# A change to a kernel

A Trainium2 kernel in raw Bass. Each change is traced through the code before it is run; then its result is given, and at the end why.

## The inputs

From the reference program:

~~~python
D_MODEL = 1024
BATCH = 1
SEQ = 1024
DEPTH = 1
PLE_DIM = 256
C_RW = D_MODEL // 2
RW_HEAD = 64
RW_HEADS = C_RW // RW_HEAD
DECAY_LORA = 64
AAA_LORA = 64
GATE_LORA = 128
RW_COLS = 3 * C_RW + 2 * DECAY_LORA + 2 * AAA_LORA + GATE_LORA
RW_GN_EPS = RW_HEAD * 1e-5
C_DA = D_MODEL - C_RW
DA_HEADS = 4
DA_V_DIM = C_DA // DA_HEADS
DA_QK_DIM = DA_V_DIM // 2
DA_COLS = 3 * C_DA
IN_COLS = RW_COLS + DA_COLS
D_MIX = C_RW + C_DA
Q_BLOCK = 128
N_EXPERTS = 32
TOP_K = 4
D_FF = D_MODEL
SWIGLU_ALPHA = 1.702
SWIGLU_LIMIT = 7.0
EXPERT_BLOCK = 128
NORM_EPS = 1e-6
kernel_name = "hybrid_rwkv7_diffattn_moe_encoder"
~~~

The reference program's inputs, by name, type and shape:

~~~text
x: float32 [1, 1024, 1024]
p: float32 [1, 1, 1024, 256]
norm_mix_g: float32 [1, 1024]
w_in: float32 [1, 1024, 3456]
rw_mu: float32 [1, 1920]
rw_w0: float32 [1, 2, 512]
rw_w2: float32 [1, 2, 64, 512]
rw_a0: float32 [1, 2, 512]
rw_a2: float32 [1, 2, 64, 512]
rw_g2: float32 [1, 128, 512]
rw_k_k: float32 [1, 512]
rw_k_a: float32 [1, 512]
rw_r_k: float32 [1, 8, 64]
rw_ln_g: float32 [1, 8, 64]
rw_ln_b: float32 [1, 8, 64]
da_q_norm_g: float32 [1, 64]
da_k_norm_g: float32 [1, 64]
da_lq1: float32 [1, 64]
da_lk1: float32 [1, 64]
da_lq2: float32 [1, 64]
da_lk2: float32 [1, 64]
da_subln_g: float32 [1, 128]
w_out: float32 [1, 1024, 1024]
norm_ffn_g: float32 [1, 1024]
w_router: float32 [1, 1024, 32]
b_router: float32 [1, 32]
w1: float32 [1, 32, 1024, 2048]
b1: float32 [1, 32, 2048]
w2: float32 [1, 32, 1024, 1024]
b2: float32 [1, 32, 1024]
w_ple: float32 [1, 256, 1024]
ple_norm_g: float32 [1, 1024]
w_ple_gate: float32 [1, 1024, 1024]
~~~

## The kernel

This version passes the check below. Parts that the changes do not touch are left out, as marked.

~~~python
import math
from contextlib import ExitStack
import concourse.bass as bass
from concourse import mybir
from concourse.alu_op_type import AluOpType as ALU
F32 = mybir.dt.float32
F32R = mybir.dt.float32r
BF16 = mybir.dt.bfloat16
U32 = mybir.dt.uint32
I32 = mybir.dt.int32
ACT = mybir.ActivationFunctionType
AX = mybir.AxisListType
P = 128
T, D = 1024, 1024
NT = T // P
ND = D // P
HALF = 512
C_RW = D // 2
RW_TILES = C_RW // P
HEAD = 64
# ... lines 21 to 28 left out
EXPERTS, TOP_K, D_FF = 32, 4, D
PLE = 256
BLOCKS = (T * TOP_K + EXPERTS * P) // P
ROWS = (BLOCKS + T // P) * P
# ... lines 33 to 36 left out
def row(ap, i, n=1):
    return ap[bass.ds(i, n)]
# ... lines 39 to 45 left out
    def __init__(self, eng, sem, steps, i=0, base=0):
        self.eng, self.sem, self.steps, self.i, self.base, self.at = eng, sem, steps, i, base, 0
# ... lines 48 to 52 left out
def constants(nc, k):
    with nc.semaphore("const_made") as made, nc.Block() as block:
# ... lines 55 to 108 left out
def normed_columns(nc, k, x, gain, u_high, u_rest):
    with ExitStack() as ctx:
        sb = lambda name, shape, dt=F32: ctx.enter_context(nc.sbuf_tensor(name, shape, dt))
        sem = lambda name: ctx.enter_context(nc.semaphore(name))
# ... lines 113 to 118 left out
        ps = [ctx.enter_context(nc.psum_tensor(f"tp{s}", [P, D], F32)) for s in range(2)]
# ... lines 120 to 125 left out
        V = Steps("xn0 xn1 out0 out1 rest0 rest1")
# ... lines 127 to 182 left out
def project_in(nc, k, u_high, u_rest, w_in, zT):
    R = 3
    STEPS = IN_TILES // R
    with ExitStack() as ctx:
        sb = lambda name, shape, dt=F32: ctx.enter_context(nc.sbuf_tensor(name, shape, dt))
        sem = lambda name: ctx.enter_context(nc.semaphore(name))
# ... lines 189 to 192 left out
        ps = [ctx.enter_context(nc.psum_tensor(f"zp{s}", [P, T], F32)) for s in range(R)]
        w_loaded = [sem(f"w_loaded{s}") for s in range(R)]
        z_stored = [sem(f"z_stored{s}") for s in range(R)]
        multiplied = [sem(f"multiplied{s}") for s in range(R)]
        copied = [sem(f"copied{s}") for s in range(R)]
        high_made = [sem(f"winh_made{s}") for s in range(R)]
        rest_made = [sem(f"winr_made{s}") for s in range(R)]
        block = ctx.enter_context(nc.Block())
        w_view = w_in.rearrange("(kt p) n -> p kt n", p=P)
        flat = lambda t: t[:].rearrange("p n m -> p (n m)")
        @block.sync
        def _(sp):
            for s in range(R):
                sp.dma_start(w[s][:], w_view[:, :, s * P:(s + 1) * P]).then_inc(w_loaded[s], 16)
            with sp.Fori(1, STEPS) as j:
                for s in range(R):
                    first = sp.snap(j * R * P + s * P)
                    sp.wait_ge(rest_made[s], j)
                    sp.dma_start(w[s][:], w_view[:, :, bass.ds(first, P)]).then_inc(w_loaded[s], 16)
        @block.gpsimd
        def _(pool):
            with pool.Fori(0, STEPS) as j:
                for s in range(R):
                    pool.wait_ge(copied[s], j * 2 + 2)
                    pool.dma_start(row(zT, j * R * P + s * P, P), z[s][:]).then_inc(z_stored[s], 16)
# ... lines 218 to 251 left out
        def _(act):
            def split(s, j):
# ... lines 254 to 256 left out
                nc.scalar.copy(flat(w_high[s]), flat(w[s])).then_inc(high_made[s], 1)
# ... lines 258 to 267 left out
def rwkv_prepare(nc, k, zT, mu, w0, w2, a0, a2, k_k, k_a, r_k, ops, vals, bonus, gate_in, end_decay):
    with ExitStack() as ctx:
        sb = lambda name, shape, dt=F32: ctx.enter_context(nc.sbuf_tensor(name, shape, dt))
        sem = lambda name: ctx.enter_context(nc.semaphore(name))
# ... lines 272 to 300 left out
        edge, acts, dves, pes = sem("edge"), sem("acts"), sem("dves"), sem("pes")
        stored = [sem(f"stored{d}") for d in range(2)]
        pools = sem("pools")
        kept, cut, passed = sem("kept"), sem("decay_cut"), sem("w_passed")
# ... lines 305 to 307 left out
        V = Steps("mk rk kkr sq mr rr scan0 exc0 scan1 tot1 exc1 inc1 m0 kd0 m1 kd1 kkinv wide mv rv kk "
                  "r0 k0 a0 q1 r1 k1 a1 b0 b1 bv")
# ... lines 310 to 315 left out
        def _(sp):
# ... lines 317 to 329 left out
            def store(c, here):
                for d in range(2):
                    sp.wait_ge(dves, V(f"b{d}", c) + V0.n)
                    sp.dma_start(row(ops[d], here, P), res[d][:]).then_inc(stored[d], 16)
                    sp.wait_ge(cut, c * 2 + 2)
                    sp.dma_start(row(end_decay[d], here, P), dec[d][:]).then_inc(stored[d], 16)
                sp.dma_start(row(vals, here, P), rkv[2][:]).then_inc(kept, 16)
                sp.wait_ge(dves, V("bv", c) + V0.n)
                sp.dma_start(row(bonus, here, P), bon[:]).then_inc(kept, 16)
            with sp.Fori(0, RW_TILES - 1) as c:
                here, first = sp.snap(c * P), sp.snap(c * P + P)
                sources = [row(zT[i * C_RW:(i + 1) * C_RW], first, P) for i in range(3)]
                sp.wait_ge(dves, V("rv", c) + V0.n)
# ... lines 343 to 349 left out
        def _(pool):
# ... lines 351 to 357 left out
            pool.wait_ge(acts, A0("sig"))
            pool.dma_start(gate_in, low[2][:, 1:T + 1]).then_inc(low_stored, 16)
            pool.wait_ge(low_stored, 16)
            with pool.Fori(0, RW_TILES) as c:
# ... lines 362 to 364 left out
                pool.sem_inc(passed, 1)
# ... lines 366 to 368 left out
                pool.sem_inc(passed, 1)
# ... lines 370 to 372 left out
                pool.sem_inc(passed, 1)
                for d in range(2):
                    line(f"bb{d}", tt(rate[d][:], kk[:], rate[d][:], ALU.mult))
                for d in range(2):
                    pool.wait_ge(acts, A(f"dc{d}", c) + A0.n)
                    pool.sem_inc(passed, 1)
# ... lines 379 to 386 left out
        def _(dve):
# ... lines 388 to 396 left out
            with dve.Fori(0, RW_TILES) as c:
# ... lines 398 to 438 left out
                for d in range(2):
                    dve.wait_ge(stored[d], c * 32)
# ... lines 441 to 451 left out
                dve.wait_ge(pes, M("bonus", c))
                line("bv", mul(bon[:], psD[:], v[:]))
        @block.scalar
        def _(act):
# ... lines 456 to 459 left out
            with act.Fori(0, RW_TILES) as c:
                act.wait_ge(edge, 2)
                act.wait_ge(pes, M.n * c)
                for d in range(2):
                    half = slice(d * LORA, (d + 1) * LORA)
                    act.dma_start(lw_w[d][half, :], w2[d][:, bass.ds(c * P, P)]).then_inc(lora_loaded, 16)
                    act.dma_start(lw_w[2 + d][half, :], a2[d][:, bass.ds(c * P, P)]).then_inc(lora_loaded, 16)
# ... lines 467 to 477 left out
                for d in range(2):
                    act.wait_ge(dves, vdone("exc0" if d == 0 else "inc1"))
                    act.wait_ge(stored[d], c * 32)
# ... lines 481 to 514 left out
def rwkv_scan(nc, k, ops, vals, end_decay, y, yb=None):
    PAIRS = T // P
    UNITS = RW_TILES * PAIRS
    with ExitStack() as ctx:
        sb = lambda name, shape, dt=F32: ctx.enter_context(nc.sbuf_tensor(name, shape, dt))
        sem = lambda name: ctx.enter_context(nc.semaphore(name))
        dirs, slots = range(2), range(2)
# ... lines 522 to 534 left out
        U = lambda name: sb(name, [P, 4, P])
        E0, X0, X1, X2, X3, X4 = (U(f"X_{n}") for n in "e01234")
        D0, N1, N2, D1, E1, D2, E2, D3, Z1, Z2, T3, T4 = (U(f"N_{n}") for n in range(12))
# ... lines 538 to 543 stand in the diff
        loaded = [sem(f"unit_loaded{s}") for s in slots]
        slot_free = [sem(f"slot_free{s}") for s in slots]
        y_stored = [sem(f"y_stored{s}") for s in slots]
# ... lines 547 to 552 stand in the diff
        rest_act, rest_dve, rest_pe = sem("rest_act"), sem("rest_dve"), sem("rest_pe")
        SA = Steps("ta0 tv0 b00 b01 ta1 tv1 b10 b11")
        SV = Steps("kj0 kj1 bj0 bj1 e0")
# ... lines 556 to 560 left out
        RV = Steps("mt rt00 rt01 rt10 rt11 mid0 mid1 y0 y1 end0 end1")
        RP = Steps("ua mt yr rt mid0 mid1 end0 end1 y0 y1")
        by_unit = lambda ps, d: ps[:, d * 2 * P:(d + 1) * 2 * P].rearrange("p (h k e) -> p h k e", h=2, k=2)
        quad = lambda ps: ps[:].rearrange("p (u n) -> p u n", u=4)
        four = lambda m: m.unsqueeze(1).to_broadcast([P, 4, P])
# ... lines 566 to 575 left out
        def _(sp):
            with sp.Fori(0, RW_TILES) as c:
                with sp.Fori(0, PAIRS // 2) as j:
                    for s in slots:
# ... lines 580 to 583 left out
                        for d in dirs:
# ... lines 585 to 587 left out
                            for h in range(2):
                                rows = slice(h * HEAD, (h + 1) * HEAD)
                                sp.dma_start(byhead[s][d][rows, 2 * h:2 * h + 2, :],
                                             row(ops[d, h * HEAD:], chan, HEAD)[:, 0:2, tok]).then_inc(loaded[s], 16)
                            sp.dma_start(vc[s][d][:], row(vals, chan, P)[:, tok]).then_inc(loaded[s], 16)
                            sp.dma_start(ended[s][d][:],
                                         row(end_decay[d], chan, P)[:, bass.ds(ch0[d], 2)]).then_inc(loaded[s], 16)
        @block.gpsimd
        def _(pool):
# ... lines 597 to 607 left out
            def front(s, i, nth):
                pool.wait_ge(loaded[s], nth * 160 + 160)
                pool.sem_inc(passed, 1)
# ... lines 611 to 614 left out
                pool.wait_ge(kept, i + 1)
                pool.wait_ge(start_pe, SP("bj1", i))
                pool.sem_inc(slot_free[s], 1)
# ... lines 618 to 623 stand in the diff
                    pool.dma_start(row(y[d], t0, P)[:, bass.ds(c * P, P)], yo[s][:, d, :]).then_inc(y_stored[s], 16)
                pool.wait_ge(y_stored[s], nth * 32 + 32)
                pool.sem_inc(yo_free, 1)
# ... lines 627 to 646 left out
        def _(act):
            if yb is not None:
                act.dma_start(yb.rearrange("(n p) d -> p n d", p=P),
# ... lines 650 to 699 left out
        def _(dve):
# ... lines 701 to 715 left out
            def body(s, i, front, rest, more):
                line, r = Line(dve, front_dve, FV, i), 1 - s
                after = Line(dve, rest_dve, RV, i - 1)
                def added(name, out, ps, x):
# ... lines 720 to 731 left out
                if rest:
                    dve.wait_ge(rest_pe, RP("mt", i - 1))
# ... lines 734 to 771 left out
            for d in dirs:
                nc.vector.memset(st[d][0][:], 0.0).then_inc(cleared, 1)
            rounds(dve, start, body)
        @block.tensor
        def _(pe):
            mm = lambda out, lhsT, rhs, start=True, stop=True: nc.tensor.matmul(
                out, lhsT, rhs, start=start, stop=stop)
            flat = lambda t: t.rearrange("p h e -> p (h e)")
            of = lambda t: (lambda u: t[:, u, :])
            def each(ps, lhsT, rhs, width=P):
                for u in range(4):
                    last = mm(pb[ps][:, u * width:(u + 1) * width], lhsT(u), rhs(u))
                return last
            def turned(ps, src):
                for u in range(4):
                    last = nc.tensor.transpose(pb[ps][:, u * P:(u + 1) * P], src(u), k.ident[:])
                return last
            sp = lambda instruction: instruction.then_inc(start_pe, 1)
            def transposes(d, s):
                for n, src in enumerate((opt[s][d][:, 0, :], opt[s][d][:, 2, :], opt[s][d][:, 3, :], vc[s][d][:])):
                    last = nc.tensor.transpose(pb[7 - 2 * d][:, n * P:(n + 1) * P], src, k.ident[:])
                sp(last)
            def chunk_matrix(at, s):
                ps, n, d = ((6, 3, 0), (4, 3, 1), (2, 2, 0), (7, 2, 1))[at]
                sp(mm(pb[ps][:], opt[s][d][:, n, :], byhead[s][d][:].rearrange("p m i -> p (m i)")))
            def body(s, i, front, rest, more):
# ... lines 798 to 801 left out
                rv = lambda name: pe.wait_ge(rest_dve, RV(name, i - 1))
                fp = lambda instruction: instruction.then_inc(front_pe, 1)
                rp = lambda instruction: instruction.then_inc(rest_pe, 1)
                def state(ps, n):
                    for d in dirs:
                        c = n if d == 0 else 1 - n
# ... lines 808 to 815 stand in the diff
                    if front:
                        pe.wait_ge(start_dve, SV("kj0", i))
                    rp(each(6, of(X5[r]), lambda u: xa[r][:, u // 2, u % 2, :, :].rearrange("p k e -> p (k e)")))
# ... lines 819 to 823 left out
                if rest:
# ... lines 825 to 827 left out
                    for d in dirs:
                        last = mm(pb[7][:, d * 2 * P:(d + 1) * 2 * P], flat(ua[:, d, 1, :, :]), bk[r][:, d, :, 0, :])
                    rp(last)
                    for u in range(4):
                        d, h = u // 2, u % 2
                        mm(pb[5][:, u * P:(u + 1) * P], bj[r][:, d, 2 * h + 1, :], ua[:, d, :, h, :], True, False)
                        last = mm(pb[5][:, u * P:u * P + HEAD], kj[r][:, d, 2 * h + 1, :],
                                  vt[r][:, d, h * HEAD:(h + 1) * HEAD], False, True)
                    rp(last)
# ... lines 837 to 848 left out
                if rest:
                    ra("ya1")
# ... lines 851 to 857 stand in the diff
                if front:
                    fa("e2")
# ... lines 860 to 862 left out
                if rest:
                    rv("mid1")
# ... lines 865 to 869 left out
                if rest:
                    for d in dirs:
                        out = pb[6][:, d * P:(d + 1) * P]
                        mm(out, rt[d][d][:], st[d][0][:], True, False)
                        rp(mm(out, rt[d][1 - d][:], st[d][1][:], False, True))
# ... lines 875 to 924 left out
QK = E_DA // 2
def differential_attention(nc, k, zT, q_gain, k_gain, lq1, lk1, lq2, lk2, sub_gain, oT):
    QT = NT
    with ExitStack() as ctx:
        sb = lambda name, shape, dt=F32: ctx.enter_context(nc.sbuf_tensor(name, shape, dt))
        sem = lambda name: ctx.enter_context(nc.semaphore(name))
# ... lines 931 to 954 left out
        ps = [ctx.enter_context(nc.psum_tensor(f"sp{m}", [P, T], F32)) for m in maps]
# ... lines 956 to 958 left out
        acts, dves, pes, kept = sem("a_acts"), sem("a_dves"), sem("a_pes"), sem("a_kept")
# ... lines 960 to 966 left out
        V = Steps("sqq sqk ir bq q0 q1 kn " + names((3, "oc"), (1, "rs f a1"), (0, "s0 n0 s1 n1")) + " orc on")
# ... lines 968 to 972 left out
        def _(sp):
            with nc.allow_non_contiguous_dma(reason="gains as columns"):
                for m in maps:
                    rows = slice(m * QK, (m + 1) * QK)
                    sp.dma_start(gains[rows, 0:1], q_gain.rearrange("(p o) -> p o", o=1)).then_inc(par, 16)
                    sp.dma_start(gains[rows, 1:2], k_gain.rearrange("(p o) -> p o", o=1)).then_inc(par, 16)
# ... lines 979 to 992 left out
        def _(pool):
# ... lines 994 to 996 left out
            with pool.Fori(0, DA_HEADS) as h:
                pool.wait_ge(acts, A0.n + A("oT1", h))
                pool.dma_start(row(oT, h * P + C_RW, P), oc[:]).then_inc(kept, 16)
            pool.wait_ge(kept, 16 * DA_HEADS)
        @block.vector
        def _(dve):
# ... lines 1003 to 1015 left out
            with dve.Fori(0, DA_HEADS) as h:
# ... lines 1017 to 1021 left out
                flat = lambda t: t[:].rearrange("p a t m -> p (a t m)")
# ... lines 1023 to 1025 left out
                for m in maps:
                    rows = slice(m * QK, (m + 1) * QK)
# ... lines 1028 to 1065 left out
        def _(act):
# ... lines 1067 to 1072 left out
            with act.Fori(0, DA_HEADS) as h:
# ... lines 1074 to 1109 left out
                act.wait_ge(pes, M("oT", h))
# ... lines 1111 to 1115 left out
        def _(pe):
            with pe.Fori(0, DA_HEADS) as h:
# ... lines 1118 to 1141 left out
                for i in range(ROUNDS):
# ... lines 1143 to 1149 left out
                    if 0 <= t < QT:
# ... lines 1151 to 1153 left out
                        for n in range(NT):
                            last = nc.tensor.transpose(tp[:, n * P:(n + 1) * P], at[:, n * P:(n + 1) * P], k.ident[:])
# ... lines 1156 to 1163 left out
                                                    start=(n == 0), stop=(n == NT - 1))
                        last.then_inc(pes, 1)
                pe.wait_ge(dves, vdone("on"))
# ... lines 1167 to 1173 stand in the diff
        slots = range(2)
        yf = [sb(f"yf{s}", [P, NT, P]) for s in slots]
        yb = [sb(f"yb{s}", [P, NT, P]) for s in slots]
# ... lines 1177 to 1184 left out
        gp = [ctx.enter_context(nc.psum_tensor(f"ggp{s}", [P, T], F32)) for s in slots]
        once, y_loaded = sem("once"), [sem(f"y_in{s}") for s in slots]
        o_stored = [sem(f"o_out{s}") for s in slots]
        acts, dves, pes = sem("g_acts"), sem("g_dves"), sem("g_pes")
        A = Steps("root0 root1")
        V = Steps(" ".join(f"sum{s} mean{s} meand{s} cent{s} sq{s} var{s} inv{s} norm{s} aff{s} bon{s} gate{s}" for s in slots))
        M = Steps("gate0 turn0 gate1 turn1")
        LOOPS = RW_TILES // 2
        block = ctx.enter_context(nc.Block())
        @block.sync
        def _(sp):
            with nc.allow_non_contiguous_dma(reason="gains as columns"):
                sp.dma_start(gains[:, 0, :], ln_g.rearrange("(n p) -> p n", p=P)).then_inc(once, 16)
                sp.dma_start(gains[:, 1, :], ln_b.rearrange("(n p) -> p n", p=P)).then_inc(once, 16)
            sp.dma_start(g2s[:], g2).then_inc(once, 16)
            sp.dma_start(gin[:], gate_in).then_inc(once, 16)
            for c in range(RW_TILES):
# ... lines 1202 to 1205 left out
                for d, t in ((0, yf), (1, yb)):
                    sp.dma_start(t[s][:], y[d][:, chan].rearrange("(n p) c -> p n c", p=P)).then_inc(y_loaded[s], 16)
                sp.dma_start(bv[s][:], bonus[chan, :]).then_inc(y_loaded[s], 16)
        @block.gpsimd
        def _(pool):
            for c in range(RW_TILES):
                s = c % 2
                pool.wait_ge(dves, V(f"gate{s}", c // 2))
                pool.dma_start(oT[c * P:(c + 1) * P, :], oc[s][:]).then_inc(o_stored[s], 16)
            for s in slots:
# ... lines 1216 to 1221 stand in the diff
                    act.wait_ge(dves, V(f"var{s}", j))
                    line(f"root{s}", nc.scalar.activation(stat[:, 2, :], stat[:, 1, :], ACT.Sqrt,
                                                          bias=k.eps[:, 2:3], scale=1.0 / HEAD))
        @block.vector
        def _(dve):
            dve.wait_ge(once, 64)
            with dve.Fori(0, LOOPS) as j:
                line = Line(dve, dves, V, j)
                for s in slots:
                    heads = lambda t: t[:].rearrange("p n (h e) -> p (n h) e", e=HEAD)
                    wide = lambda i: stat[:, i, :].unsqueeze(2).to_broadcast([P, NT * 2, HEAD])
                    col = lambda i: gains[:, i, bass.ds(j * 2 + s, 1)]
                    flat = lambda t: t[:].rearrange("p n c -> p (n c)")
                    dve.wait_ge(y_loaded[s], j * 48 + 48)
                    line(f"sum{s}", nc.vector.tensor_tensor(flat(yf[s]), flat(yf[s]), flat(yb[s]), ALU.add))
                    line(f"mean{s}", nc.vector.tensor_reduce(stat[:, 0, :], heads(yf[s]), AX.X, ALU.add))
                    line(f"meand{s}", nc.vector.tensor_scalar(stat[:, 0, :], stat[:, 0, :], 1.0 / HEAD, None, ALU.mult))
                    line(f"cent{s}", nc.vector.tensor_tensor(heads(yc), heads(yf[s]), wide(0), ALU.subtract))
                    line(f"sq{s}", nc.vector.tensor_tensor(flat(yb[s]), flat(yc), flat(yc), ALU.mult))
                    line(f"var{s}", nc.vector.tensor_reduce(stat[:, 1, :], heads(yb[s]), AX.X, ALU.add))
# ... lines 1242 to 1246 left out
                    line(f"aff{s}", nc.vector.tensor_scalar(oc[s][:], tp[s][:], col(0), col(1), ALU.mult, ALU.add))
                    line(f"bon{s}", nc.vector.tensor_tensor(oc[s][:], oc[s][:], bv[s][:], ALU.add))
                    line(f"gate{s}", nc.vector.tensor_tensor(oc[s][:], oc[s][:], gp[s][:], ALU.mult))
        @block.tensor
        def _(pe):
            pe.wait_ge(once, 64)
            for c in range(RW_TILES):
# ... lines 1254 to 1256 left out
                for h in range(2):
                    last = nc.tensor.matmul(gp[s][:, h * HALF:(h + 1) * HALF], g2s[:, c * P:(c + 1) * P],
                                            gin[:, h * HALF:(h + 1) * HALF], start=True, stop=True)
                last.then_inc(pes, 1)
                pe.wait_ge(dves, V(f"norm{s}", j))
# ... lines 1262 to 1273 stand in the diff
        expert = sb("expert", [P, EXPERTS], I32)
        expertf = sb("expertf", [P, EXPERTS])
        ot = [sb(f"ot{s}", [P, ND, P]) for s in slots]
        xt = [sb(f"xin{s}", [P, D]) for s in slots]
        ht = [sb(f"ht{s}", [P, D]) for s in slots]
        mt = [sb(f"mtok{s}", [P, D]) for s in slots]
        mT = [sb(f"mT{s}", [P, ND, P]) for s in slots]
        carrier = sb("rcarrier", [P, 1])
        sq = sb("hsq", [P, D])
        st = [sb(f"hst{s}", [P, 2]) for s in slots]
# ... lines 1284 to 1291 left out
        once, made = sem("r_once"), sem("r_made")
        loaded = [sem(f"r_loaded{s}") for s in slots]
        stored = [sem(f"r_stored{s}") for s in slots]
        acts, dves, pes = sem("r_acts"), sem("r_dves"), sem("r_pes")
        V0 = Steps("expertf")
        A = Steps(" ".join(f"sq{s} root{s} mTa{s} mTb{s} exp{s}" for s in slots))
        V = Steps(" ".join(f"h{s} inv{s} m{s} logit{s} max{s} idx{s} idf{s} neg{s} hot0{s} hot1{s} hot2{s} hot3{s} "
                           f"inve{s} gate{s}" for s in slots))
        M = Steps(" ".join(f"turn{s} logit{s}" for s in slots))
        mixed = sem("r_mixed")
        LOOPS = NT // 2
        block = ctx.enter_context(nc.Block())
        oT_v = oT.rearrange("(n p) t -> p n t", p=P)
        @block.sync
        def _(sp):
# ... lines 1307 to 1313 stand in the diff
                    sp.wait_ge(stored[s], j * 32)
                    sp.dma_start(ot[s][:], oT_v[:, :, bass.ds(first, P)]).then_inc(loaded[s], 16)
                    sp.dma_start(xt[s][:], row(x, first, P)).then_inc(loaded[s], 16)
        @block.gpsimd
        def _(pool):
            pool.iota(expert[:], [[1, EXPERTS]], base=0, channel_multiplier=0).then_inc(made, 1)
            with pool.Fori(0, LOOPS) as j:
                for s in slots:
                    first = j * 2 * P + s * P
                    pool.wait_ge(dves, V0.n + V(f"m{s}", j))
                    pool.dma_start(row(h1, first, P), ht[s][:]).then_inc(stored[s], 16)
                    pool.dma_start(row(m, first, P), mt[s][:]).then_inc(stored[s], 16)
            for s in slots:
                pool.wait_ge(stored[s], 32 * LOOPS)
        @block.scalar
        def _(act):
            with act.Fori(0, LOOPS) as j:
                line = Line(act, acts, A, j)
                vdone = lambda name: V0.n + V(name, j)
                for s in slots:
                    act.wait_ge(dves, vdone(f"h{s}"))
                    line(f"sq{s}", nc.scalar.activation(sq[:], ht[s][:], ACT.Square, accum_out=st[s][:, 0:1]))
                    line(f"root{s}", nc.scalar.activation(st[s][:, 1:2], st[s][:, 0:1], ACT.Sqrt,
# ... lines 1337 to 1345 left out
        @block.vector
        def _(dve):
# ... lines 1348 to 1354 stand in the diff
                    tile = bass.ds(j * 2 + s, 1)
                    dve.wait_ge(mixed, j * 2 + s + 1)
                    dve.wait_ge(loaded[s], j * 32 + 32)
                    line(f"h{s}", nc.vector.tensor_tensor(ht[s][:], hp[s][:], xt[s][:], ALU.add))
                    dve.wait_ge(acts, A(f"root{s}", j))
                    line(f"inv{s}", nc.vector.reciprocal(st[s][:, 0:1], st[s][:, 1:2]))
                    line(f"m{s}", nc.vector.scalar_tensor_tensor(out=mt[s][:], in0=ht[s][:], scalar=st[s][:, 0:1],
                                                                 in1=gb[:], op0=ALU.mult, op1=ALU.mult))
                    dve.wait_ge(pes, M(f"logit{s}", j))
                    line(f"logit{s}", nc.vector.tensor_tensor(lg[s][:], lp[s][:, 0:EXPERTS], br[:], ALU.add))
# ... lines 1365 to 1370 left out
                    for q in range(TOP_K):
                        line(f"hot{q}{s}", nc.vector.tensor_scalar(
                            chosen[:, tile, q, :].rearrange("p a e -> p (a e)"), expertf[:], ixf[s][:, q:q + 1],
                            None, ALU.is_equal))
                    dve.wait_ge(acts, A(f"exp{s}", j))
                    line(f"inve{s}", nc.vector.reciprocal(ixf[s][:, 6:7], ixf[s][:, 6:7]))
                    line(f"gate{s}", nc.vector.tensor_scalar(
# ... lines 1378 to 1384 stand in the diff
                    for n in range(ND):
                        last = nc.tensor.matmul(hp[s][:, h * HALF:(h + 1) * HALF], ot[s][:, n, :],
                                                wo[:, n, h * HALF:(h + 1) * HALF], start=(n == 0), stop=(n == ND - 1))
                last.then_inc(mixed, 1)
            def route(s, j):
                pe.wait_ge(dves, V0.n + V(f"m{s}", j))
                for n in range(ND):
                    last = nc.tensor.transpose(tp[:, n * P:(n + 1) * P], mt[s][:, n * P:(n + 1) * P], k.ident[:])
                last.then_inc(pes, 1)
                pe.wait_ge(acts, A(f"mTb{s}", j))
                for n in range(ND):
                    last = nc.tensor.matmul(lp[s][:, 0:EXPERTS], mT[s][:, n, :], wr[:, n, :],
                                            start=(n == 0), stop=(n == ND - 1))
                last.then_inc(pes, 1)
            mix(0, 0)
            with pe.Fori(0, LOOPS - 1) as j:
# ... lines 1401 to 1404 left out
            mix(1, LOOPS - 1)
            route(0, LOOPS - 1)
            route(1, LOOPS - 1)
def place_rows(nc, k, chosen, row_of, table, row_token):
    with ExitStack() as ctx:
        sb = lambda name, shape, dt=F32: ctx.enter_context(nc.sbuf_tensor(name, shape, dt))
        sem = lambda name: ctx.enter_context(nc.semaphore(name))
# ... lines 1412 to 1423 left out
        rp = ctx.enter_context(nc.psum_tensor("rp", [P, HALF], F32))
        cp = ctx.enter_context(nc.psum_tensor("cp", [P, HALF], F32))
        dves, pes, made, zeroed, scattered = (sem(f"p_{n}") for n in "dves pes made zeroed scattered".split())
        V = Steps("m0 m1 m cnt one " + " ".join(f"ge{n} nb{n}" for n in range(1, T // P)) +
                  " incl first tab0 tab1 tab2 none start rank prod dest cast")
# ... lines 1429 to 1468 left out
        def _(pool):
# ... lines 1470 to 1480 left out
            pool.wait_ge(scattered, 16 * NT * TOP_K)
LIMIT, ALPHA = 7.0, 1.702
PARTS = 3
def split_biases(nc, b1, b2, biases):
    F = 2 * D_FF + D
    with ExitStack() as ctx:
        sb = lambda name, shape, dt=F32: ctx.enter_context(nc.sbuf_tensor(name, shape, dt))
        rest = sb("brest", [EXPERTS, F])
        part = [sb(f"bpart{i}", [EXPERTS, F], BF16) for i in range(PARTS)]
        loaded, split, stored = (ctx.enter_context(nc.semaphore(f"b_{n}")) for n in ("loaded", "split", "stored"))
        V = Steps("part0 rest1 part1 rest2 part2")
        block = ctx.enter_context(nc.Block())
        @block.sync
        def _(sp):
            sp.dma_start(rest[:, 0:2 * D_FF], b1).then_inc(loaded, 16)
            sp.dma_start(rest[:, 2 * D_FF:F], b2).then_inc(loaded, 16)
            for i in range(PARTS):
                sp.wait_ge(split, V(f"part{i}"))
                sp.dma_start(biases[:, i, :], part[i][:]).then_inc(stored, 16)
            sp.wait_ge(stored, 16 * PARTS)
# ... lines 1501 to 1508 left out
def expert_rows(nc, k, m, row_token, table, w1, w2, biases, yb):
# ... lines 1510 to 1512 left out
    with ExitStack() as ctx:
        sb = lambda name, shape, dt=F32: ctx.enter_context(nc.sbuf_tensor(name, shape, dt))
        sem = lambda name: ctx.enter_context(nc.semaphore(name))
# ... lines 1516 to 1529 left out
        sig = [sb(f"sig{h}", [P, HALF]) for h in range(2)]
# ... lines 1531 to 1537 left out
        idx_loaded, gathered, y_stored, passed = sem("idx_in"), sem("gathered"), sem("y_out"), sem("e_passed")
# ... lines 1539 to 1544 left out
        dves, x_rest, high_made, rest_made = sem("e_dves"), sem("x_rest"), sem("high_made"), sem("rest_made")
        V = Steps("glu0 lin0 mul0 act0 glu1 lin1 mul1 act1")
        flat = lambda t: t.rearrange("p n t -> p (n t)")
# ... lines 1548 to 1574 left out
        def _(pool):
            def fetch(n):
                pool.dma_start(idx[:], row(row_token, n * P, P)).then_inc(idx_loaded, 16)
                pool.wait_ge(idx_loaded, n * 16 + 16)
                pool.sem_inc(passed, 1)
# ... lines 1580 to 1590 left out
            pool.sem_inc(passed, 1)
        @block.scalar
        def _(act):
            def copy_x(n):
                act.wait_ge(x_turned, n * 2 + 2)
                nc.scalar.copy(flat(x_parts[0][:, 0:Q, :]), tp[0][:]).then_inc(x_low, 1)
            def high(c, e):
                act.wait_ge(w_loaded[c], e * 32 + 32)
                nc.scalar.copy(flat(w_high[c]), flat(w[c])).then_inc(high_made, 1)
            def sigmoid(h, n):
                act.wait_ge(dves, V(f"glu{h}", n))
                nc.scalar.activation(sig[h][:], glu[h][:], ACT.Sigmoid, scale=ALPHA).then_inc(sigmoid_done, 1)
            def copy_act(h, n):
                act.wait_ge(act_turned, n * 2 + 1 + h)
                nc.scalar.copy(flat(aT[:, Q * h:Q * h + Q, :]), tp[h][:]).then_inc(act_copied, 1)
            def body(n, e, last_block):
# ... lines 1607 to 1622 left out
                act.dma_start(row(yb, n * P, P), yo[:]).then_inc(y_stored, 16)
# ... lines 1624 to 1630 left out
        def _(dve):
            def copy_x(n):
                dve.wait_ge(x_turned, n * 2 + 1)
                nc.vector.tensor_copy(flat(x_parts[0][:, Q:ND, :]), tp[1][:]).then_inc(x_high, 1)
# ... lines 1635 to 1670 left out
        def _(pe):
# ... lines 1672 to 1696 left out
            def body(n, e, last_block):
# ... lines 1698 to 1716 left out
                for c in (4, 5):
                    for q in range(Q, ND):
# ... lines 1719 to 1723 left out
def finish(nc, k, h1, yb, row_of, gates, p, w_ple, ple_gain, w_gate, out):
    NP = PLE // P
    with ExitStack() as ctx:
        sb = lambda name, shape, dt=F32: ctx.enter_context(nc.sbuf_tensor(name, shape, dt))
        sem = lambda name: ctx.enter_context(nc.semaphore(name))
        slots = range(2)
        wg = sb("wgate", [P, ND, D])
        wp = sb("wple", [P, NP, D])
        gb = sb("pgain", [P, D])
        ht = [sb(f"fh{s}", [P, D]) for s in slots]
        pt = [sb(f"fp{s}", [P, PLE]) for s in slots]
        rows = [[sb(f"frow{s}{q}", [P, D]) for q in range(TOP_K)] for s in slots]
        hT = [sb(f"fhT{s}", [P, ND, P]) for s in slots]
        pT = [sb(f"fpT{s}", [P, NP, P]) for s in slots]
        sg = sb("fsig", [P, D])
        es = sb("fe", [P, D])
        sq = sb("fsq", [P, D])
        st = sb("fst", [P, 2])
        ot = [sb(f"fo{s}", [P, D]) for s in slots]
        tp = ctx.enter_context(nc.psum_tensor("ftp", [P, D], F32))
# ... lines 1744 to 1750 stand in the diff
        acts, dves, pes, added = sem("f_acts"), sem("f_dves"), sem("f_pes"), sem("f_added")
        A = Steps("pT ha hb sq root sig")
        V = Steps("inv e g out")
        R = Steps(" ".join(f"r{q}" for q in range(TOP_K)))
        M = Steps("pT hT e g")
        LOOPS = NT // 2
        block = ctx.enter_context(nc.Block())
        @block.sync
# ... lines 1759 to 1765 stand in the diff
                    sp.wait_ge(stored[s], j * 16)
                    sp.dma_start(ht[s][:], row(h1, first, P)).then_inc(loaded[s], 16)
# ... lines 1768 to 1782 stand in the diff
                    line = Line(act, acts, A, i)
                    act.wait_ge(pes, M("pT", i))
                    line("pT", nc.scalar.copy(pT[s][:].rearrange("p n t -> p (n t)"), pp[:, 0:PLE]))
# ... lines 1786 to 1789 left out
                            tp[:, n * HALF:(n + 1) * HALF]))
                    act.wait_ge(pes, M("e", i))
                    line("sq", nc.scalar.activation(sq[:], ep[:], ACT.Square, accum_out=st[:, 0:1]))
                    line("root", nc.scalar.activation(st[:, 0:1], st[:, 0:1], ACT.Sqrt, bias=k.eps[:, 0:1],
# ... lines 1794 to 1803 stand in the diff
                line = Line(dve, added, R, i)
                dve.wait_ge(loaded[s], nth * 32 + 32)
                dve.wait_ge(fetched[s], nth * 64 + 64)
                for q in range(TOP_K):
                    line(f"r{q}", nc.vector.scalar_tensor_tensor(
                        out=ht[s][:], in0=rows[s][q][:],
                        scalar=gates[:, bass.ds(i, 1), q:q + 1].rearrange("p a q -> p (a q)"),
                        in1=ht[s][:], op0=ALU.mult, op1=ALU.add))
            def tile(s, i, nth, more):
                line = Line(dve, dves, V, i)
                dve.wait_ge(acts, A("root", i))
                line("inv", nc.vector.reciprocal(st[:, 1:2], st[:, 0:1]))
                line("e", nc.vector.scalar_tensor_tensor(out=es[:], in0=ep[:], scalar=st[:, 1:2], in1=gb[:],
                                                         op0=ALU.mult, op1=ALU.mult))
                if more:
                    add_rows(1 - s, i + 1, nth + s)
                dve.wait_ge(acts, A("sig", i))
# ... lines 1821 to 1827 stand in the diff
                    tile(s, j * 2 + s, j, True)
            tile(0, NT - 2, LOOPS - 1, True)
# ... lines 1830 to 1836 stand in the diff
                    pe.wait_ge(loaded[s], j * 32 + 32)
                    for n in range(NP):
                        last = nc.tensor.transpose(pp[:, n * P:(n + 1) * P], pt[s][:, n * P:(n + 1) * P], k.ident[:])
                    last.then_inc(pes, 1)
                    pe.wait_ge(added, R(f"r{TOP_K - 1}", i))
                    for n in range(ND):
                        last = nc.tensor.transpose(tp[:, n * P:(n + 1) * P], ht[s][:, n * P:(n + 1) * P], k.ident[:])
                    last.then_inc(pes, 1)
                    pe.wait_ge(acts, A("pT", i))
                    for h in range(2):
                        for n in range(NP):
                            last = nc.tensor.matmul(ep[:, h * HALF:(h + 1) * HALF], pT[s][:, n, :],
# ... lines 1849 to 1854 stand in the diff
                                                    wg[:, n, h * HALF:(h + 1) * HALF], start=(n == 0), stop=(n == ND - 1))
                    last.then_inc(pes, 1)
def build_layer(nc, x, p, norm_mix_g, w_in, rw_mu, rw_w0, rw_w2, rw_a0, rw_a2, rw_g2, rw_k_k, rw_k_a, rw_r_k,
                rw_ln_g, rw_ln_b, da_q_norm_g, da_k_norm_g, da_lq1, da_lk1, da_lq2, da_lk2, da_subln_g, w_out,
                norm_ffn_g, w_router, b_router, w1, b1, w2, b2, w_ple, ple_norm_g, w_ple_gate, out):
    scratch = lambda name, shape, dt=F32: nc.dram_tensor(name, shape, dt, kind="Internal").ap()
# ... lines 1861 to 1863 left out
    bonus = scratch("bonus", [C_RW, T])
    gate_in = scratch("gate_in", [P, T])
    end_decay = scratch("end_decay", [2, C_RW, NCH])
    y = scratch("scan_y", [2, T, C_RW])
    oT = scratch("mixed", [D, T])
    h1 = scratch("h1", [T, D])
    m = scratch("ffn_in", [T, D])
    row_token = scratch("row_token", [ROWS, 1], U32)
    yb = scratch("expert_out", [ROWS, D])
    biases = scratch("biases", [EXPERTS, PARTS, 2 * D_FF + D], BF16)
    flat = lambda ap: ap.rearrange("h n -> (h n)")
    x, p, out = x[0], p[0, 0], out[0]
    with ExitStack() as ctx:
        sb = lambda name, shape, dt=F32: ctx.enter_context(nc.sbuf_tensor(name, shape, dt))
        class k:
            ident = sb("ident", [P, P])
            eps = sb("eps", [P, 3])
        gates = sb("gates", [P, NT, TOP_K])
        row_of = sb("row_of", [P, NT * TOP_K], U32)
        table = sb("table", [P, 3, EXPERTS], I32)
        with ExitStack() as early:
            sb = lambda name, shape, dt=F32: early.enter_context(nc.sbuf_tensor(name, shape, dt))
# ... lines 1886 to 1891 left out
            chosen = sb("chosen", [P, NT, TOP_K, EXPERTS])
            constants(nc, k)
            split_biases(nc, b1[0], b2[0], biases)
            with nc.sbuf_tensor("u_high", [P, ND, T], F32R) as u_high, nc.sbuf_tensor("u_rest", [P, ND, T], F32R) as u_rest:
                normed_columns(nc, k, x, norm_mix_g[0], u_high, u_rest)
                project_in(nc, k, u_high, u_rest, w_in[0], zT)
            rwkv_prepare(nc, k, zT, rw_mu[0], rw_w0[0], rw_w2[0], rw_a0[0], rw_a2[0], rw_k_k[0], rw_k_a[0],
                         flat(rw_r_k[0]), ops, vals, bonus, gate_in, end_decay)
# ... lines 1900 to 1907 stand in the diff
INPUTS = ("x p norm_mix_g w_in rw_mu rw_w0 rw_w2 rw_a0 rw_a2 rw_g2 rw_k_k rw_k_a rw_r_k rw_ln_g rw_ln_b "
          "da_q_norm_g da_k_norm_g da_lq1 da_lk1 da_lq2 da_lk2 da_subln_g w_out norm_ffn_g w_router b_router "
# ... lines 1910 to 1924 left out
~~~

## The check

Each version is built for the chip and then run in the instruction-level simulator with its race detector on. The run must end, and the outputs must be finite and agree with the reference within bounds. A version can fail by a data race, a semaphore race, a deadlock, NaN or inf, wrong values, a read of memory that it has not written, or a refusal by the build. The simulator fills memory that was never written with NaN and refuses most reads of bytes that still belong to an earlier tile. The race detector takes semaphore waits and drains, with what follows from them, as order. Queue order serves between TensorE's matmuls and transposes, except in the row-tile case below; on another engine it does not order a compute instruction's write after an earlier compute instruction's read, whatever the distance. It also counts as data races, when nothing orders them, two engines on one PSUM bank and 32-partition quadrant, reads included; two matmuls from different row tiles of one tiling mode into one bank and quadrant; and two Pool instructions in which different Q7 cores both read or both write the same 16 partitions, the cores being counted from each operand's start partition. A wait on an engine's compute instruction covers its earlier compute instructions. Most reads of SBUF or PSUM bytes last written under another tensor's name are refused, padding included.

## Change 1, to the kernel above

~~~diff
--- before.py
+++ after.py
@@ -538,6 +538,7 @@
         ua = sb("ua", [P, 2, 2, 2, HEAD])
         ya = sb("ya", [P, 2, 2, 2, HEAD])
         mt = sb("mt", [P, 2, 2, P])
+        mt1 = sb("mt1", [P, 4, P])
         rt = [[sb(f"rt{d}{c}", [P, P]) for c in range(2)] for d in dirs]
         st = [[sb(f"st{d}{n}", [P, P]) for n in range(2)] for d in dirs]
         pb = [ctx.enter_context(nc.psum_tensor(f"pb{n}", [P, HALF], F32)) for n in range(8)]
@@ -547,6 +548,7 @@
         yo_free = sem("yo_free")
         yb_zeroed = sem("yb_zeroed")
         zeroed, cleared, passed = sem("zeroed"), sem("cleared"), sem("s_passed")
+        mt1_made = sem("mt1_made")
         kept, x0_made = sem("kept_r"), sem("x0_made")
         front_act, front_dve, front_pe = sem("front_act"), sem("front_dve"), sem("front_pe")
         start_act, start_dve, start_pe = sem("start_act"), sem("start_dve"), sem("start_pe")
@@ -618,6 +620,9 @@
                 pool.wait_ge(start_dve, SV("e0", i))
                 pool.tensor_tensor(X0[:], E0[:], four(k.ident[:]), ALU.add).then_inc(x0_made, 1)
             def store(s, i, c, j, nth):
+                pool.wait_ge(rest_dve, RV("mt", i))
+                pool.tensor_tensor(mt1[:], mt[:].rearrange("p d c n -> p (d c) n"), four(k.ident[:]), ALU.add
+                                   ).then_inc(mt1_made, 1)
                 pool.wait_ge(rest_dve, RV("end1", i))
                 for d in dirs:
                     t0 = j * (2 * P) + s * P if d == 0 else j * (-2 * P) + (PAIRS - 1 - s) * P
@@ -808,8 +813,7 @@
                         out = pb[ps][:, d * P:(d + 1) * P]
                         mm(out, bk[r][:, d, c, 0, :], flat(ua[:, d, 0, :, :]), True, False)
                         mm(out, bk[r][:, d, c, 1, :], vt[r][:, d, :], False, False)
-                        mm(out, k.ident[:], st[d][n][:], False, False)
-                        rp(mm(out, mt[:, d, c, :], st[d][n][:], False, True))
+                        rp(mm(out, mt1[:, 2 * d + c, :], st[d][n][:], False, True))
                 if rest:
                     pe.wait_ge(front_act, FA("xv", i - 1))
                     pe.wait_ge(front_dve, FV("x5", i - 1))
@@ -851,7 +855,7 @@
                     for d in dirs:
                         last = nc.tensor.transpose(pb[6][:, d * P:(d + 1) * P], flat(ya[:, d, 1, :, :]), k.ident[:])
                     rp(last)
-                    rv("mt")
+                    pe.wait_ge(mt1_made, i)
                     if not front:
                         rv("rt11")
                     state(7, 0)
@@ -1167,7 +1171,7 @@
                 for t in range(QT):
                     last = nc.tensor.transpose(tp[:, t * P:(t + 1) * P], o_all[:, t, :], k.ident[:])
                 last.then_inc(pes, 1)
-def finish_rwkv(nc, k, y, bonus, gate_in, g2, ln_g, ln_b, oT):
+def finish_rwkv(nc, k, y, bonus, gate_in, g2, ln_g, ln_b, oT, w_out, wo, wo_loaded):
     with ExitStack() as ctx:
         sb = lambda name, shape, dt=F32: ctx.enter_context(nc.sbuf_tensor(name, shape, dt))
         sem = lambda name: ctx.enter_context(nc.semaphore(name))
@@ -1216,6 +1220,7 @@
                 pool.wait_ge(o_stored[s], 16 * LOOPS)
         @block.scalar
         def _(act):
+            act.dma_start(wo[:], w_out.rearrange("(n p) e -> p n e", p=P)).then_inc(wo_loaded, 16)
             with act.Fori(0, LOOPS) as j:
                 line = Line(act, acts, A, j)
                 for s in slots:
@@ -1262,12 +1267,11 @@
                 for n in range(NT):
                     last = nc.tensor.transpose(tp[s][:, n * P:(n + 1) * P], yf[s][:, n, :], k.ident[:])
                 last.then_inc(pes, 1)
-def mix_out_and_route(nc, k, x, oT, w_out, ffn_gain, w_router, b_router, h1, m, chosen, gates):
+def mix_out_and_route(nc, k, x, oT, wo, wo_loaded, ffn_gain, w_router, b_router, h1, m, chosen, gates):
     with ExitStack() as ctx:
         sb = lambda name, shape, dt=F32: ctx.enter_context(nc.sbuf_tensor(name, shape, dt))
         sem = lambda name: ctx.enter_context(nc.semaphore(name))
         slots = range(2)
-        wo = sb("wo", [P, ND, D])
         wr = sb("wr", [P, ND, EXPERTS])
         br = sb("br", [P, EXPERTS])
         gb = sb("gb", [P, D])
@@ -1307,7 +1311,6 @@
             sp.dma_start(wr[:], w_router.rearrange("(n p) e -> p n e", p=P)).then_inc(once, 16)
             sp.dma_start(br[:], b_router.rearrange("(o e) -> o e", o=1).to_broadcast([P, EXPERTS])).then_inc(once, 16)
             sp.dma_start(gb[:], ffn_gain.rearrange("(o e) -> o e", o=1).to_broadcast([P, D])).then_inc(once, 16)
-            sp.dma_start(wo[:], w_out.rearrange("(n p) e -> p n e", p=P)).then_inc(once, 16)
             with sp.Fori(0, LOOPS) as j:
                 for s in slots:
                     first = sp.snap(j * 2 * P + s * P)
@@ -1348,7 +1351,7 @@
             line = Line(dve, dves, V0)
             dve.wait_ge(made, 1)
             line("expertf", nc.vector.tensor_copy(expertf[:], expert[:]))
-            dve.wait_ge(once, 64)
+            dve.wait_ge(once, 48)
             with dve.Fori(0, LOOPS) as j:
                 line = Line(dve, dves, V, j, V0.n)
                 for s in slots:
@@ -1378,7 +1381,8 @@
                         gates[:, tile, :].rearrange("p a q -> p (a q)"), gt[s][:], ixf[s][:, 6:7], None, ALU.mult))
         @block.tensor
         def _(pe):
-            pe.wait_ge(once, 64)
+            pe.wait_ge(once, 48)
+            pe.wait_ge(wo_loaded, 16)
             def mix(s, j):
                 pe.wait_ge(loaded[s], j * 32 + 32)
                 for h in range(2):
@@ -1744,7 +1748,7 @@
         pp = ctx.enter_context(nc.psum_tensor("fpp", [P, HALF], F32))
         ep = ctx.enter_context(nc.psum_tensor("fep", [P, D], F32))
         gp = ctx.enter_context(nc.psum_tensor("fgp", [P, D], F32))
-        once, passed = sem("f_once"), sem("f_passed")
+        once, gate_loaded = sem("f_once"), sem("f_gate_loaded")
         loaded = [sem(f"f_loaded{s}") for s in slots]
         fetched = [sem(f"f_rows{s}") for s in slots]
         stored = [sem(f"f_stored{s}") for s in slots]
@@ -1759,7 +1763,6 @@
         def _(sp):
             sp.dma_start(wp[:], w_ple.rearrange("(n p) e -> p n e", p=P)).then_inc(once, 16)
             sp.dma_start(gb[:], ple_gain.rearrange("(o e) -> o e", o=1).to_broadcast([P, D])).then_inc(once, 16)
-            sp.dma_start(wg[:], w_gate.rearrange("(n p) e -> p n e", p=P)).then_inc(once, 16)
             with sp.Fori(0, LOOPS) as j:
                 for s in slots:
                     first = sp.snap(j * 2 * P + s * P)
@@ -1768,15 +1771,22 @@
                     sp.dma_start(pt[s][:], row(p, first, P)).then_inc(loaded[s], 16)
         @block.gpsimd
         def _(pool):
-            for i in range(NT):
+            for i in range(NT + 2):
                 s = i % 2
+                if i < NT:
+                    if i >= 2:
+                        pool.wait_ge(added, R(f"r{TOP_K - 1}", i - 2))
+                    for q in range(TOP_K):
+                        pool.indirect_dma_start(rows[s][q][:], None, yb, bass.IndirectOffsetOnAxis(
+                            ap=row_of[:, i * TOP_K + q:i * TOP_K + q + 1], axis=0)).then_inc(fetched[s], 16)
                 if i >= 2:
-                    pool.wait_ge(added, R(f"r{TOP_K - 1}", i - 2))
-                for q in range(TOP_K):
-                    pool.indirect_dma_start(rows[s][q][:], None, yb, bass.IndirectOffsetOnAxis(
-                        ap=row_of[:, i * TOP_K + q:i * TOP_K + q + 1], axis=0)).then_inc(fetched[s], 16)
+                    pool.wait_ge(dves, V("out", i - 2))
+                    pool.dma_start(row(out, (i - 2) * P, P), ot[s][:]).then_inc(stored[s], 16)
+            for s in slots:
+                pool.wait_ge(stored[s], 16 * LOOPS)
         @block.scalar
         def _(act):
+            act.dma_start(wg[:], w_gate.rearrange("(n p) e -> p n e", p=P)).then_inc(gate_loaded, 16)
             with act.Fori(0, LOOPS) as j:
                 for s in slots:
                     i = j * 2 + s
@@ -1794,10 +1804,6 @@
                                                       scale=1.0 / D))
                     act.wait_ge(pes, M("g", i))
                     line("sig", nc.scalar.activation(sg[:], gp[:], ACT.Sigmoid))
-                    act.wait_ge(dves, V("out", i))
-                    act.dma_start(row(out, j * 2 * P + s * P, P), ot[s][:]).then_inc(stored[s], 16)
-            for s in slots:
-                act.wait_ge(stored[s], 16 * LOOPS)
         @block.vector
         def _(dve):
             def add_rows(s, i, nth):
@@ -1821,7 +1827,7 @@
                 line("g", nc.vector.tensor_tensor(es[:], es[:], sg[:], ALU.mult))
                 dve.wait_ge(loaded[s], nth * 32 + 32)
                 line("out", nc.vector.tensor_tensor(ot[s][:], es[:], ht[s][:], ALU.add))
-            dve.wait_ge(once, 48)
+            dve.wait_ge(once, 32)
             add_rows(0, 0, 0)
             with dve.Fori(0, LOOPS - 1) as j:
                 for s in slots:
@@ -1830,7 +1836,7 @@
             tile(1, NT - 1, LOOPS - 1, False)
         @block.tensor
         def _(pe):
-            pe.wait_ge(once, 48)
+            pe.wait_ge(once, 32)
             with pe.Fori(0, LOOPS) as j:
                 for s in slots:
                     i = j * 2 + s
@@ -1849,6 +1855,7 @@
                                                     wp[:, n, h * HALF:(h + 1) * HALF], start=(n == 0), stop=(n == NP - 1))
                     last.then_inc(pes, 1)
                     pe.wait_ge(acts, A("hb", i))
+                    pe.wait_ge(gate_loaded, 16)
                     for h in range(2):
                         for n in range(ND):
                             last = nc.tensor.matmul(gp[:, h * HALF:(h + 1) * HALF], hT[s][:, n, :],
@@ -1900,8 +1907,11 @@
             rwkv_scan(nc, k, ops, vals, end_decay, y, yb)
             differential_attention(nc, k, zT, da_q_norm_g[0], da_k_norm_g[0], da_lq1[0], da_lk1[0], da_lq2[0],
                                    da_lk2[0], da_subln_g[0], oT)
-            finish_rwkv(nc, k, y, bonus, gate_in, rw_g2[0], flat(rw_ln_g[0]), flat(rw_ln_b[0]), oT)
-            mix_out_and_route(nc, k, x, oT, w_out[0], norm_ffn_g[0], w_router[0], b_router[0], h1, m, chosen, gates)
+            with nc.sbuf_tensor("wo", [P, ND, D], F32) as wo, nc.semaphore("wo_loaded") as wo_loaded:
+                finish_rwkv(nc, k, y, bonus, gate_in, rw_g2[0], flat(rw_ln_g[0]), flat(rw_ln_b[0]), oT,
+                            w_out[0], wo, wo_loaded)
+                mix_out_and_route(nc, k, x, oT, wo, wo_loaded, norm_ffn_g[0], w_router[0], b_router[0], h1, m,
+                                  chosen, gates)
             place_rows(nc, k, chosen, row_of, table, row_token)
         expert_rows(nc, k, m, row_token, table, w1[0], w2[0], biases, yb)
         finish(nc, k, h1, yb, row_of, gates, p, w_ple[0], ple_norm_g[0], w_ple_gate[0], out)
~~~

### Trace

1. Hunks in order.
 - Scan: new `mt1` [P,4,P] F32 (2 KiB a partition) and semaphore `mt1_made`.
 - Scan, Pool `store`: a wait on `RV("mt", i)` and an add of `mt` and identity into `mt1`.
 - Scan, PE `state`: the identity matmul and the `mt` matmul become one matmul with `mt1[:, 2 * d + c, :]`. `rv("mt")` becomes a wait on `mt1_made`.
 - `finish_rwkv`: ACT loads `wo` under `wo_loaded`.
 - `mix_out_and_route`: `wo` comes from outside; `once` goes from 64 to 48; PE waits on `wo_loaded`.
 - `finish`: `passed` is dropped and `gate_loaded` added; the `wg` load goes from SP to ACT; `once` goes from 48 to 32.
 - `finish`, Pool: the loop runs NT + 2 trips and stores `out`. ACT loses its `out` wait, its store and its last waits.
 - `build_layer`: `wo` and its semaphore span two phases.

2. Is the algebra of `mt1` right? The old pair gave ident.T @ st + mt.T @ st; the new matmul gives (mt + I).T @ st. The flattening `p d c n -> p (d c) n` puts (d, c) at 2d + c, the index PE uses. The first matmul of the group keeps start True and the last keeps stop True, and one `rp` per direction remains, so the RP counts hold. Pool reads and writes SBUF only, all from partition 0, and `four(k.ident[:])` is already an operand of the X0 add.

3. Do the counts of `mt1_made` match? Body i handles the rest of unit i-1. Store 0 brings the count to 1, and body 1 waits for 1. In a middle trip, body 16 waits for 16, met by store of unit 15; the last rest, body 32, waits for 32 after unit 31.

4. Can Pool overwrite `mt1` under PE? For unit u+1 Pool waits for `RV("mt", u+1)`. DVE makes that after `dve.wait_ge(rest_pe, RP("mt", i - 1))`, and PE issues that step after both states of unit u. The chain covers the read. In the other direction, DVE rewrites `mt` for u+1 only after that same RP step, and PE passed `mt1_made` ≥ u+1 before it, so Pool's read is over. Dropping `rv("mt")` also drops a guard of bank 7, but Pool's increment follows the same DVE step, which restores it transitively.

5. Could the new wait lock the scan? Pool must get past `front` of unit i to reach `store` of unit i-1, if that is its order; the driver loop is in left-out lines. `front` needs `SP("bj1", i)` and `SV("e0", i)`. PE waits for `SV("kj0", i)` before the `ua` product in bank 6, so the start work of unit i has at least begun before the new wait. Where `bj1` and `e0` stand is not printed; no cycle can be shown.

6. `wo`: ACT starts its load in `finish_rwkv`, where the tensor is already allocated outside that function's stack, so its bytes overlap none of that phase's tensors. Only PE's `mix` reads it, after `pe.wait_ge(wo_loaded, 16)`. One DMA gives 16. `once` now has `wr`, `br`, `gb`: 48, matching both waits.

7. `wg`: one load gives `gate_loaded` 16, and PE waits for that before the only matmuls that read `wg`. `once` has `wp` and `gb`: 32, matching both waits.

8. Pool loop in `finish`. Trips 0 and 1 issue gathers only. Trip 2 waits for r3 of tile 0, gathers tile 2 into slot 0, waits for `V("out", 0)`, and stores tile 0. Trip 5 handles gather 5 and store 3. Trips 8 and 9 store tiles 6 and 7. Each slot gets 4 stores, 64 = 16 * LOOPS. Does the wait for `out` of tile 0 starve anything? Tile 0 calls `add_rows` for tile 1, whose gathers went out in trip 1. Loads of tile 2 by SP wait for store 0, which Pool reaches without them. No cycle.

9. Is `ot[s]` free when DVE rewrites it? DVE waits for `loaded[s]`, issued by SP after `sp.wait_ge(stored[s], j * 16)`. For tile 2 that is stored[0] ≥ 16, so store 0 has landed. The same chain protects `ht[s]` and `pt[s]`.

10. What did the removed ACT wait `act.wait_ge(dves, V("out", i))` order? It held ACT at the end of tile i until DVE had finished that tile, before ACT's writes of tile i+1: `pT`, `hT`, `sq`, `st`, `sg`. Only `sq`, `st` and `sg` are single buffers.

11. `st[:, 0:1]`: ACT's `sq` of tile 1 waits for `M("e", 1)`. PE issues that after `pe.wait_ge(added, R(f"r{TOP_K - 1}", i))` for tile 1, and DVE runs `add_rows` of tile 1 after `inv` and `e` of tile 0. Hence `st` and also `ep` are protected.

12. `sg`: DVE's `line("g", ... es[:], es[:], sg[:] ...)` of tile 0 reads it after `sig` of tile 0, and comes after `add_rows` of tile 1. ACT's `sig` of tile 1 writes the same single `sg` after `act.wait_ge(pes, M("g", i))`. Does any wait carry DVE's `g` of tile 0 to it? PE tile 1 waits for:
 - `loaded[1]` ≥ 32: SP had only stored ≥ 0 to meet;
 - r3 of tile 1: before `g` of tile 0 in DVE's queue;
 - `pT` and `hb` of tile 1: ACT's own steps;
 - `gate_loaded`.
None includes `g` of tile 0. In a middle pair, tile 4 to 5, `loaded[1]` ≥ 96 requires stored[1] ≥ 32, tile 3's output, and SP's earlier wait covers tile 2's; again not tile 4. The last pair, 6 to 7, is alike. ACT's left-out lines 1786 to 1789 sit with the `ha` and `hb` copies; no printed line there waits on `dves`.

13. Does timing save it? DVE usually reads `sg` well before PE finishes the next gate product, so values may well be right. But the Trainium skill's architecture page says engines run independently and synchronise only through semaphores, so nothing orders this write after the read, and the detector judges by waits.

14. Weighing: the scan, `wo`, `wg` and store changes close on printed lines, apart from the unprinted Pool driver order. The missing order on `sg` between ACT's `sig` of tile i+1 and DVE's `g` of tile i holds on every trip. The forecast is a data race on SBUF `fsig`.

Verdict before the run: it fails with a data race (chance of passing: 6 in 100).

### Result

The version failed with a data race.

~~~text
RaceCondition: Single-core race (core 0)
WRITE(fsig) without proper synchronization with prior op READ(fsig) which is DVE instruction #2344, but this WRITE is only synchronized with DVE instructions through #2343.
Prior Instruction I-6943 : DVE TensorTensor wait:S[f_acts]>=R[DVE_tmp_6940] out=[dt.float32@fe_set:[[1024, 128], [1, 1024]]] in=[dt.float32@fe_set:[[1024, 128], [1, 1024]], dt.float32@fsig_set:[[1024, 128], [1, 1024]]] op=AluOpType.mult  update:S[f_dves]++1
Current Instruction I-6853 : ACT Activation wait:S[f_pes]>=R[Activation_tmp_6850] out=[dt.float32@fsig_set:[[1024, 128], [1, 1024]]] in=[dt.float32@fgp_set:[[1024, 128], [1, 1024]], 0, 1, 0] func=ActivationFunctionType.Sigmoid  update:S[f_acts]++1
~~~

## Trying a fix

Step 12 found this: I-6943, DVE #2344, is `g` of tile i reading `fsig`; I-6853 is ACT's `sig` of tile i+1, ordered only through #2343. ACT must wait on `dves` past that `g`; `V("inv", i)` suffices and stays positive in tile 0.

~~~diff
--- before.py
+++ after.py
@@ -1804,4 +1804,5 @@
                                                       scale=1.0 / D))
                     act.wait_ge(pes, M("g", i))
+                    act.wait_ge(dves, V("inv", i))
                     line("sig", nc.scalar.activation(sg[:], gp[:], ACT.Sigmoid))
         @block.vector
~~~

`V("inv", i)` is 4i + 1, so it covers `g` and `out` of tile i-1 before `sg` is rewritten. DVE makes `inv` after ACT's `root` of tile i and before its wait for `sig`, so no cycle arises. Pool keeps the stores. Of the other single buffers, `st`, `es`, `ep` and `gp` have chains on printed lines. What remains is a second fault behind the first, perhaps in left-out lines or at the kernel's end. Chance of passing: 90 in 100.

The patched version passed the check.

The run confirms that the wait closes the reported race and locks nothing in the simulator; it is not proven on a chip, where the patched version was not run. This is a cure: the new wait orders a real overwrite of `sg`. It also holds `sig` of a tile behind `out` of the previous tile and `inv` of its own, a little more than the reader `g` needs. The chain of `es` is not wholly on printed lines, as the try had it: only DVE touches that buffer, and its order rests on `Line`, whose body is left out. A second slot for `sg` is another place to mend.

## Why change 1 failed

The deciding rule is the check's, that waits and what follows from them make order between engines, together with the Trainium skill's architecture page: engines synchronise only through semaphores. In the kernel before the change, `act.wait_ge(dves, V("out", i))` at the end of ACT's tile gave the protection, since `out` follows `g`.

On a chip nothing forbids the overwrite either, but PE and ACT have a whole tile of work between `r3` and the next `sig`, so whether it would strike is not settled (not run).

The trace in hindsight. Step 12 decided it: it listed what PE waits for before `M("g", 1)` and found that `r3` of the next tile stands before `g` in DVE's queue. Its figures recount: tile 5 needs `loaded[1]` ≥ 96, hence `stored[1]` ≥ 32, which is tiles 1 and 3.

Step 5 left the scan's Pool order open because the driver lines are not printed. The patched version ran to its end, so the new scan wait did not lock in the simulator. Step 12 also rested on lines 1786 to 1789, left out; the failing run showed that no wait there covers `g`. No second fault showed once the wait was added.

To carry over. When a store moves to another engine and takes its wait along, list every buffer that the old engine, or an engine that waits on it, rewrites in a later trip, and find for each a remaining chain of waits that reaches past its last reader, not just to the instruction before it.
